# A change to a kernel

A Trainium2 kernel in raw Bass for eight cores. Each change is traced through the code before it is run; then its result is given, and at the end why.

## The inputs

From the reference program:

~~~python
D_MODEL = 1024
BATCH = 1
SEQ = 256
DEPTH = 1
MIX_WIDTH = D_MODEL
FOURIER_WIDTH = D_MODEL // 4
FOURIER_GROUPS = 4
FOURIER_GROUP_DIM = FOURIER_WIDTH // FOURIER_GROUPS
ATTN_WIDTH = MIX_WIDTH - FOURIER_WIDTH
HEAD_DIM = 64
ATTN_HEADS = ATTN_WIDTH // HEAD_DIM
IN_PROJ_WIDTH = FOURIER_WIDTH + 3 * ATTN_WIDTH
DILATED_BRANCHES = ((128, 1), (512, 4), (2048, 16))
Q_BLOCK = 128
ROPE_THETA = 10000.0
NEG_INF = -1e30
PEER_N_KEYS = 128
PEER_N_EXPERTS = PEER_N_KEYS * PEER_N_KEYS
PEER_HEADS = 8
PEER_KEY_DIM = 128
PEER_HALF = PEER_KEY_DIM // 2
PEER_TOPK = 16
TOKEN_CHUNK = 128
LN_EPS = 1e-5
DEEPNORM_ALPHA = (2.0 * DEPTH) ** 0.25
DEEPNORM_BETA = (8.0 * DEPTH) ** -0.25
kernel_name = "hymba_fnet_longnet_peer_encoder"
_drawn_inputs = setup_inputs
def setup_inputs(seed: int = 0) -> dict:
    key = jax.random.key(seed)
    ks = jax.random.split(key, 18)
    d = D_MODEL
    x = _normal(ks[0], (BATCH, SEQ, d), 1.0)
    c = _normal(ks[1], (BATCH, d), 1.0)
    positions = (jnp.arange(SEQ, dtype=jnp.int32)[None, :]
                 + jax.random.randint(ks[2], (BATCH, 1), 0, 1024, dtype=jnp.int32))
    w_ada = _normal(ks[3], (DEPTH, d, 6 * d), 0.2 * d ** -0.5)
    b_ada = _normal(ks[4], (DEPTH, 6 * d), 0.01)
    w_in = _normal(ks[5], (DEPTH, d, IN_PROJ_WIDTH), d ** -0.5)
    b_in = _normal(ks[6], (DEPTH, IN_PROJ_WIDTH), 0.01)
    w_fourier = _normal(ks[7], (DEPTH, FOURIER_GROUPS, FOURIER_GROUP_DIM, FOURIER_GROUP_DIM), FOURIER_GROUP_DIM ** -0.5)
    w_out = _normal(ks[8], (DEPTH, MIX_WIDTH, d), DEEPNORM_BETA * MIX_WIDTH ** -0.5)
    b_out = _normal(ks[9], (DEPTH, d), 0.01)
    ln1_gain = 1.0 + _normal(ks[10], (DEPTH, d), 0.02)
    ln1_bias = _normal(ks[11], (DEPTH, d), 0.02)
    w_peer_q = _normal(ks[12], (DEPTH, d, PEER_HEADS * PEER_KEY_DIM), d ** -0.5)
    peer_subkeys = _normal(ks[13], (DEPTH, PEER_HEADS, 2, PEER_N_KEYS, PEER_HALF), PEER_HALF ** -0.5)
    peer_u = _normal(ks[14], (DEPTH, PEER_N_EXPERTS, d), d ** -0.5)
    peer_v = _normal(ks[15], (DEPTH, PEER_N_EXPERTS, d), DEEPNORM_BETA)
    ln2_gain = 1.0 + _normal(ks[16], (DEPTH, d), 0.02)
    ln2_bias = _normal(ks[17], (DEPTH, d), 0.02)
    return {"x": x, "c": c, "positions": positions,
            "w_ada": w_ada, "b_ada": b_ada, "w_in": w_in, "b_in": b_in,
            "w_fourier": w_fourier, "w_out": w_out, "b_out": b_out,
            "ln1_gain": ln1_gain, "ln1_bias": ln1_bias,
            "w_peer_q": w_peer_q, "peer_subkeys": peer_subkeys,
            "peer_u": peer_u, "peer_v": peer_v,
            "ln2_gain": ln2_gain, "ln2_bias": ln2_bias}
def setup_inputs(seed=0):
    import zlib
    import numpy as np
    out = dict(_drawn_inputs(seed))
    spreads = {}
    factors = {'b_in': 3.024, 'ln2_gain': 2.86, 'ln2_bias': 2.874}
    for name, (base, spread) in spreads.items():
        noise = np.random.default_rng([zlib.crc32(name.encode()), seed]).standard_normal(out[name].shape)
        drawn = base * np.exp(spread * noise) if base else spread * noise
        out[name] = __import__('jax').numpy.asarray(drawn.astype(out[name].dtype))
    for name, factor in factors.items():
        out[name] = (out[name] * factor).astype(out[name].dtype)
    return out
~~~

## The kernel

This version passes the check below. Parts that the changes do not touch are left out, as marked.

~~~python
import math
import numpy as np
import concourse.bass as bass
from concourse import mybir
from contextlib import ExitStack
NCORES = 8
D, S = 1024, 256
KD = D // 128
OWN = S // NCORES
NJ = 128 // OWN
QC = D // NJ
FW, AW, NH, HD = 256, 768, 12, 64
NI = NH // NJ
NEXP, NK, PH, TOPK = 16384, 128, 8, 16
ALPHA = 2.0 ** 0.25
EPS = 1e-5
HEAD = [[2 * j, (8, 10, 9, 11)[j], 2 * j + 1] for j in range(NJ)]
WK, WV, WQ, WF, WEND = 0, AW, 2 * AW, 3 * AW, 3 * AW + FW
PITCH = 4096 + 256
WIN_PITCH, X_PITCH = 2 * WEND + 256, 2 * D + 256
T_MASK, T_SEQ, T_SUM, T_FREQ, T_IOTA, T_END = 0, 64, 192, 256, 288, 304
R_GAIN1, R_BIAS1, R_GAIN2, R_BIAS2, R_END = (n * QC for n in range(5))
R_GATE1, R_BOUT, R_GATE2, R_SPREAD = (n * QC for n in range(4))
R_OPEN_END = R_SPREAD + 128
M_C, M_SCALE1, M_SHIFT1, M_SCALE2, M_SHIFT2, M_VALUE, M_END = 0, 8, 16, 24, 32, 40, 46
K_TABLE, K_WF, K_CHAN, K_SMALL, K_POS, K_END = 0, 304, 432, 560, 608, 616
SLOTS = 9
GATHERS = 2 * TOPK
IDS_AT = (0, 1, 8, 16, 17, 24)
LATE = 2
SPLIT, HALF = 3, QC // 2
KEEP = {**{n: (512, 512) for n in range(GATHERS - 8, GATHERS - 3)}, GATHERS - 3: (512,)}
KEEP_LAST = 256
LOW_DVE = 512
def peer_encoder(nc, x, pack, rows, open_rows, in_bias, ada1, win, wmid, skt,
                 peer_uv, out):
    f32, f32r, i32, u32 = mybir.dt.float32, mybir.dt.float32r, mybir.dt.int32, mybir.dt.uint32
    ALU, ACT, AX = mybir.AluOpType, mybir.ActivationFunctionType, mybir.AxisListType
    with ExitStack() as ctx:
        base = (nc.sbuf_base + 63) // 64 * 64
        top = [0]
        def at(name, word, n, dt=f32):
            return nc.alloc_sbuf_tensor_at(name, [128, n], dt, offset=base + 4 * word)
        def new(name, n, dt=f32):
            top[0] += (n + 7) // 8 * 8
            return at(name, top[0] - (n + 7) // 8 * 8, n, dt)
        def sem(name):
            return ctx.enter_context(nc.semaphore(name))
        SLOT = [9216 * (n // 2) + 4096 * (n % 2) for n in range(8)]
        top[0] = 36864
        piece = [at(f"slot{n}", SLOT[n], 4096 + 1024 * (n % 2)) for n in range(8)]
        experts = at("experts", SLOT[4], SLOTS * 2 * D)
        STAGE = SLOT[7]
        rows4 = at("rows4", STAGE, R_END + NI * HD)
        bias_row = at("bias_row", STAGE + 1216, AW + FW)
        win_hi = [at(f"win_hi{q}", SLOT[2 * q], 2 * 2 * AW, f32r) for q in range(4)]
# ... lines 57 to 67 left out
        h2x = at("h2x", R3, KD * 128)
        prob, probT = new("prob", NI * S), new("probT", NI * S)
        wsel = at("wsel", top[0] - 2 * NI * S, GATHERS * OWN)
        mod2 = at("mod2", top[0] - 2 * NI * S, 2 * QC)
        acc, rope_w = at("acc", top[0] - 2 * NI * S, 512), at("rope_w", top[0] - 2 * NI * S + 512, 192)
        rowq, row_open = new("rowq", R_END), new("row_open", R_OPEN_END)
        xqs, x1, gate1, gate2, tq, hq = (new(n, QC) for n in ("xqs", "x1", "gate1", "gate2", "tq", "hq"))
        ht = at("ht", top[0] - 5 * QC, 2 * 2 * S)
        qr = at("qr", top[0] - 5 * QC, 2 * NI * HD)
        gtn, gt = new("gtn", KD * 64), new("gt", KD * 64)
        cands = at("cands", top[0] - 512, 512)
        mixT, h2T, qpT = new("mixT", KD * OWN), new("h2T", KD * OWN), new("qpT", 2 * 128)
        wcs_mask = new("wcs_mask", 512)
        wcs, mask = wcs_mask[:, 0:256], wcs_mask[:, 256:512]
        ident_t, same_t, group_t = new("ident", 128), new("same", 128), new("group", NJ)
        qz = new("qz", NH * OWN)
        packed = new("packed", K_END)
        const, smalls = packed[:, K_TABLE:K_TABLE + T_END], packed[:, K_SMALL:K_SMALL + M_END]
        wf, chans = packed[:, K_WF:K_WF + 128], packed[:, K_CHAN:K_CHAN + 128]
        poss = packed[:, K_POS:K_POS + 3].bitcast(i32)
        ones = new("ones", 128)
        csil, csilr = new("csil", 8), new("csilr", KD * OWN)
        modc, modc2 = new("modc", 16), new("modc2", 16)
        posf = new("posf", 3)
        rope_t = new("rope_t", 96)
        rope_cs = new("rope_cs", 192)
        stat, stat4 = new("stat", 16), new("stat4", 12 * NJ)
        eps = new("eps", 2)
        smax, ssum = new("smax", 6), new("ssum", 6)
        zt = new("zt", 128)
        subx = at("subx", R2, 512)
        candx = at("candx", R2 + 512, 256)
        onehot = at("onehot", R2 + 768, 256)
        cand8 = at("cand8", R2 + 1024, 64)
        sv, tv = new("sv", 64), new("tv", 32)
        si, tpos = new("si", 64, u32), new("tpos", 32, u32)
        sif, places = new("sif", 64), new("places", 16, u32)
        key_id, ids, lead = new("key_id", 16), new("ids", 32, i32), new("lead", 2)
        late_ids = new("late_ids", 3 * LATE, i32)
        gate, gsum, dots, act_w = new("gate", 32), new("gsum", 4), new("dots", 32), new("act_w", 32)
        assert base + 4 * top[0] <= 229376, top[0]
        PS = ctx.enter_context(nc.psum_tensor("PS", [128, 4096], f32))
        SCORE, PROBT = (7, 2, 5), (4, 1, 3)
        FLIP = (2, 5, 6, 7)
        SUB = ((0, 6), (1, 7))
        def bank(n, a=0, b=512):
            return PS[:, 512 * n + a:512 * n + b]
        group4 = group_t[:, :]
        stat_own, stat_quads = (a.rearrange("p (j b) -> p j b", j=NJ) for a in (stat4[:, 0:6 * NJ], bank(5, 0, 6 * NJ)))
        halves_own = stat4[:, :].rearrange("p (j b) -> p j b", j=NJ)
        halves_quads = bank(5, 0, 12 * NJ)
        ident = ident_t[:, :]
        maskT = const[:, T_MASK:T_MASK + 64].rearrange("p (t n) -> p t n", t=2)
        seq = const[:, T_SEQ:T_SEQ + 128].rearrange("p (t n) -> p t n", t=2)
        seq_sum = const[:, T_SUM:T_SUM + 64]
        same_token = same_t[:, :]
        sel4 = row_open[0:4, R_SPREAD:R_OPEN_END]
        own = same_t[:, 0:OWN]
        freq = const[:, T_FREQ:T_FREQ + 32]
        iota16 = const[:, T_IOTA:T_IOTA + 16]
        hn3 = hn[:, :].rearrange("p (t d) -> p t d", t=2)
        hnT3 = hnT[:, :].rearrange("p (k t) -> p k t", k=KD)
        ht4 = ht[:, :].rearrange("p (b k t) -> p b k t", b=2, k=2)
        hT_hi3 = hT_hi[:, :].rearrange("p (k t) -> p k t", k=KD)
        hT_lo3 = hT_lo[:, :].rearrange("p (k t) -> p k t", k=KD)
        hi3 = [w[:, :].rearrange("p (k n) -> p k n", k=2) for w in win_hi]
        lo3 = [w[:, :].rearrange("p (k n) -> p k n", k=2) for w in win_lo]
        gtn3 = gtn[:, :].rearrange("p (k n) -> p k n", k=KD)
        gt3 = gt[:, :].rearrange("p (k n) -> p k n", k=KD)
        csilr3 = csilr[:, :].rearrange("p (k t) -> p k t", k=KD)
        keys3 = keys[:, :].rearrange("p (t n) -> p t n", t=2)
        keyT3 = keyT[:, :].rearrange("p (n t) -> p n t", n=6)
        vals3 = vals[:, :].rearrange("p (t n) -> p t n", t=2)
        prob3 = prob[:, :].rearrange("p (i k) -> p i k", i=NI)
        probT4 = probT[:, :].rearrange("p (i k q) -> p i k q", i=NI, k=2)
# ... lines 143 to 148 left out
        rope_w4 = rope_w[:, :].rearrange("p (a t f) -> p a t f", a=2, t=3)
        wsel3 = wsel[:, :].rearrange("p (n t) -> p n t", n=GATHERS)
        def row(n):
            return rowq[:, n:n + QC]
        def expert(n):
            return experts[:, 2 * D * (n % SLOTS):2 * D * (n % SLOTS + 1)]
        def expert_u(n):
            return expert(n)[:, 0:D]
        def expert_v(n):
            return expert(n)[:, D:2 * D]
        def expert_in(eng, n):
            eng.wait_ge(in_expert[n % SLOTS], 16 * (n // SLOTS + 1))
        ADA, WIN = [0, 2, 4, 6], [1, 3, 5, 7]
# ... lines 162 to 164 left out
        def mid3(n):
            return piece[n % 8][:, 0:4096].rearrange("p (k n) -> p k n", k=4)
# ... lines 167 to 173 left out
        in_late_v = [[sem(f"in_late_v{n}_{h}") for n in range(LATE)] for h in range(2)]
        stored = sem("stored")
        ones_ok, qz_zero, csil_ok, csilr_ok = sem("ones_ok"), sem("qz_zero"), sem("csil_ok"), sem("csilr_ok")
        pe_rows, rows_ok, hn_ok, pe_hnT, hnT_ok = (
            sem("pe_rows"), sem("rows_ok"), sem("hn_ok"), sem("pe_hnT"), sem("hnT_ok"))
        pe_gt, gtn_ok, pe_wcs, wcs_ok = sem("pe_gt"), sem("gtn_ok"), sem("pe_wcs"), sem("wcs_ok")
        whi_ok, wlo_dve, wlo_pool, hth_ok, htl_ok = (
            sem("whi_ok"), sem("wlo_dve"), sem("wlo_pool"), sem("hth_ok"), sem("htl_ok"))
        var_ok, root_ok, ang_ok, sin_ok = sem("var_ok"), sem("root_ok"), sem("ang_ok"), sem("sin_ok")
        acc_ok, pe_mod, mod_ok, hT_dve, hT_act, gt_ok = (
            sem("acc_ok"), sem("pe_mod"), sem("mod_ok"), sem("hT_dve"), sem("hT_act"), sem("gt_ok"))
# ... lines 185 to 194 left out
        h2x_ok = sem("h2x_ok")
        ms_ok, pe_stats, hq_ok, pe_hqT, h2T_ok = (
            sem("ms_ok"), sem("pe_stats"), sem("hq_ok"), sem("pe_hqT"), sem("h2T_ok"))
        pe_q2, q2_ok, pe_qpT, qpT_ok, pe_sub, pe_hrep = (
            sem("pe_q2"), sem("q2_ok"), sem("pe_qpT"), sem("qpT_ok"), sem("pe_sub"), sem("pe_hrep"))
        ids_ok, late_ok, topv_ok, gexp_ok, dot_ok, gelu_ok, wsel_ok, pe_y = (
            sem("ids_ok"), sem("late_ok"), sem("topv_ok"), sem("gexp_ok"), sem("dot_ok"), sem("gelu_ok"), sem("wsel_ok"), sem("pe_y"))
        pe_late, final_ok = sem("pe_late"), sem("final_ok")
        dve_chain, topk_chain, pool_chain = sem("dve_chain"), sem("topk_chain"), sem("pool_chain")
        block = ctx.enter_context(nc.Block())
        @block.sync
        def _(sp):
            sp.dma_start(hn[0:32, :], x[0:32, 0:2 * D]).then_inc(in_x, 16)
            sp.dma_start(hn[32:128, :], x[32:128, 0:2 * D]).then_inc(in_x, 16)
            sp.dma_start(packed[:, :], pack).then_inc(in_pack, 16)
            for n in (*range(16), PEERQ, PEERQ + 1, GATE2, GATE2 + 1):
                slot = piece[n % 8]
                if n == 7:
                    sp.wait_ge(pe_wcs, 1)
                if n in (8, 10, 12, 14):
                    sp.wait_ge(pe_win, (n - 8) // 2 + 1)
                if n == PEERQ:
                    sp.wait_ge(pe_gate, 1)
                if n == GATE2:
                    sp.wait_ge(pe_z, 1)
                if n in ADA:
                    sp.dma_start(slot[:, :], ada1[n // 2, :, 0:4096]).then_inc(in_piece[n], 16)
                elif n in WIN:
                    sp.dma_start(slot[:, 0:WEND], win[n // 2, :, 0:WEND]).then_inc(in_half[n // 2], 16)
                    sp.dma_start(slot[:, WEND:], win[n // 2, :, WEND:2 * WEND]).then_inc(in_piece[n], 16)
                elif n == PEERQ + 1:
                    sp.dma_start(slot[:, 0:2048], wmid[n - 8, :, 0:2048]).then_inc(in_half[4], 16)
                    sp.dma_start(slot[:, 2048:4096], wmid[n - 8, :, 2048:4096]).then_inc(in_piece[n], 16)
                else:
                    sp.dma_start(slot[:, 0:4096], wmid[n - 8, :, 0:4096]).then_inc(in_piece[n], 16)
                if n == PEERQ + 1:
                    sp.wait_ge(pe_kT, 4)
                    sp.dma_start(skT[:, :], skt).then_inc(in_sk, 16)
            sp.wait_ge(final_ok, 1)
            sp.dma_start(out, hq[:, :]).then_inc(stored, 16)
            sp.wait_ge(stored, 16)
        @block.gpsimd
        def _(pool):
            pool.memset(ident_t[:, :], 1.0).then_inc(ones_pool, 1)
            pool.wait_ge(ones_pool, 1)
            pool.affine_select(ident_t[:, :], ident_t[:, :], [[-1, 128]], ALU.is_equal, 0.0, base=0,
                               channel_multiplier=1).then_inc(ident_ok, 1)
            pool.memset(qz[:, :], 0.0).then_inc(qz_zero, 1)
            count = [0]
            def link(ins):
                count[0] += 1
                ins.then_inc(pool_chain, 1)
                pool.wait_ge(pool_chain, count[0])
            pool.wait_ge(in_pack, 16)
            link(pool.tensor_copy(posf[:, :], poss[:, :]))
            for t in range(3):
                for a in range(2):
                    last = pool.tensor_scalar(rope_w4[:, a, t, :], freq, posf[:, t:t + 1], None, ALU.mult)
            link(last)
            TURN = 2.0 * math.pi
            C1 = 6.28125
            C2 = float(np.float32(np.round((TURN - C1) * 2 ** 21) / 2 ** 21))
            C3 = float(np.float32(TURN - C1 - C2))
            ROUND = 12582912.0
            for a, lead in ((0, 0.25), (1, 0.0)):
# ... lines 260 to 271 left out
            for q in range(4):
                for kk in range(2):
                    pool.wait_ge(whi_ok, 2 * q + kk + 1)
                    c = slice(LOW_DVE, 2 * AW)
                    pool.tensor_tensor(lo3[q][:, kk, c], win3[q][:, kk, c], hi3[q][:, kk, c].bitcast(f32),
                                       ALU.subtract).then_inc(wlo_pool, 1)
            for n in range(GATHERS - LATE):
                if n in IDS_AT:
                    pool.wait_ge(ids_ok, IDS_AT.index(n) + 1)
# ... lines 281 to 288 left out
            for i in range(LATE):
                n = GATHERS - LATE + i
                pool.wait_ge(pe_y, n - SLOTS + 1)
                pool.indirect_dma_start(expert_u(n), None, half_rows,
                                        bass.IndirectOffsetOnAxis(ap=late_ids[:, i:i + 1], axis=0))\
                    .then_inc(in_expert[n % SLOTS], 16)
            for h in range(2):
                for i in range(LATE):
                    c = (1 + h) * LATE + i
                    pool.indirect_dma_start(expert_v(GATHERS - LATE + i)[:, D // 2 * h:D // 2 * h + D // 2], None,
                                            quarter_rows,
                                            bass.IndirectOffsetOnAxis(ap=late_ids[:, c:c + 1], axis=0))\
                        .then_inc(in_late_v[h][i], 16)
        @block.scalar
        def _(act):
# ... lines 304 to 311 left out
            def root():
                roots[0] += 1
                act.wait_ge(var_ok, roots[0])
                act.activation(stat[:, 14:15], stat[:, 13:14], ACT.Sqrt, bias=eps[:, 0:1]).then_inc(root_ok, 1)
            root()
            root()
            act.wait_ge(pe_rows, 1)
            act.activation(rowq[:, :], PS[:, 3072:3072 + R_END], ACT.Copy).then_inc(rows_ok, 1)
            for b in range(4):
                act.wait_ge(pe_hnT, b + 1)
# ... lines 322 to 325 left out
            def upper_weights(q, kk):
                act.wait_ge(acc_ok, q + 1)
                act.wait_ge(*((in_half[q], 16) if kk == 0 else (in_piece[WIN[q]], 16)))
                act.activation(hi3[q][:, kk, :], win3[q][:, kk, 0:2 * AW], ACT.Copy).then_inc(whi_ok, 1)
# ... lines 330 to 356 left out
            for t in range(2):
                act.wait_ge(rope_k, t + 1)
                act.activation(vals3[:, t, :], PS[:, 1536 * t + AW:1536 * t + 2 * AW], ACT.Copy).then_inc(v_ok, 1)
            act.wait_ge(pe_win, 4)
            act.activation(zt[:, :], bank(6, 192, 320), ACT.Copy).then_inc(zt_ok, 1)
# ... lines 362 to 372 left out
                act.activation(probT4[:, i, :, :], bank(PROBT[i], 0, S).rearrange("p (k q) -> p k q", k=2), ACT.Copy)\
                    .then_inc(pT_ok, 1)
            act.activation(eps[:, 1:2], eps[:, 0:1], ACT.Sqrt)
            root()
            root()
            act.wait_ge(pe_mod2, 1)
            act.activation(mod2[:, :], bank(2), ACT.Copy).then_inc(mod2_ok, 1)
            act.wait_ge(h2T_ok, 1)
            act.activation(h2x[:, :].rearrange("p (n j t) -> p n j t", n=KD, j=NJ),
                           h2T[:, :].rearrange("p (n t) -> p n t", n=KD).unsqueeze(2)
                           .to_broadcast([128, KD, NJ, OWN]), ACT.Copy).then_inc(h2x_ok, 1)
            act.wait_ge(pe_q2, 1)
            act.activation(tq[:, :], bank(2, 0, QC), ACT.Copy).then_inc(q2_ok, 1)
            act.wait_ge(pe_qpT, 1)
            act.activation(qpT[:, :], bank(4, 0, 256), ACT.Copy).then_inc(qpT_ok, 1)
            for b in range(2):
                act.wait_ge(topv_ok, b + 1)
                act.activation(gate[:, 16 * b:16 * b + 16], gate[:, 16 * b:16 * b + 16], ACT.Exp,
                               accum_out=gsum[:, b:b + 1]).then_inc(gexp_ok, 1)
            for n in range(GATHERS):
                act.wait_ge(dot_ok, n + 1)
                act.activation(act_w[:, n:n + 1], dots[:, n:n + 1], ACT.Gelu).then_inc(gelu_ok, 1)
            act.activation(eps[:, 1:2], eps[:, 0:1], ACT.Sqrt)
            root()
        @block.vector
        def _(dve):
            count = {}
            def link(ins, signal=None):
                s = dve_chain if signal is None else signal
                count[id(s)] = count.get(id(s), 0) + 1
                ins.then_inc(s, 1)
                dve.wait_ge(s, count[id(s)])
            roots, means = [0], [0]
            def inverse_root():
                roots[0] += 1
                dve.wait_ge(root_ok, roots[0])
                link(dve.reciprocal(stat[:, 15:16], stat[:, 14:15]))
            def normalise_tile(t):
                for n in range(2):
                    link(dve.bn_stats(stat[:, 6 * n:6 * n + 6], hn3[:, t, 512 * n:512 * n + 512]))
                link(dve.bn_aggr(stat[:, 12:14], stat[:, 0:12].rearrange("p (a b) -> p a b", a=2)), var_ok)
                inverse_root()
                if t == 0:
                    dve.wait_ge(pe_xq, 1)
                link(dve.tensor_scalar(hn3[:, t, :], hn3[:, t, :], stat[:, 12:13], stat[:, 15:16],
                                       ALU.subtract, ALU.mult), hn_ok)
            def quad_statistics(src):
                link(dve.bn_stats(stat[:, 0:6], src))
                link(dve.tensor_tensor(stat_own, stat[:, 0:6].unsqueeze(1).to_broadcast([128, NJ, 6]),
                                       group4.unsqueeze(2).to_broadcast([128, NJ, 6]), ALU.mult), ms_ok)
                means[0] += 1
                dve.wait_ge(pe_stats, means[0])
                link(dve.bn_aggr(stat[:, 12:14], stat_quads), var_ok)
            def weigh(q):
                dve.wait_ge(in_piece[ADA[q]], 16)
                if q >= 1:
                    dve.wait_ge(pe_mod, q)
                w = ada3[q]
                link(dve.tensor_scalar(acc[:, :], w[:, 0, :], csil[:, 0:1], None, ALU.mult))
                for k in range(1, KD):
                    link(dve.scalar_tensor_tensor(acc[:, :], w[:, k, :], csil[:, k:k + 1], acc[:, :],
                                                  ALU.mult, ALU.add), acc_ok if k == KD - 1 else None)
            def lower_weights(q, kk):
                dve.wait_ge(whi_ok, 2 * q + kk + 1)
                c = slice(0, LOW_DVE)
                dve.tensor_tensor(lo3[q][:, kk, c], win3[q][:, kk, c], hi3[q][:, kk, c].bitcast(f32),
                                  ALU.subtract).then_inc(wlo_dve, 1)
            def rotate(src, dst, tmp, n, t):
                s3, d3 = (a.rearrange("p (n two f) -> p n two f", two=2, f=32) for a in (src, dst))
                t3 = tmp.rearrange("p (n two f) -> p n two f", two=2, f=32)
                cs, sn = (rope_cs4[:, a, t, :].unsqueeze(1).to_broadcast([128, n, 32]) for a in range(2))
                dve.tensor_tensor(t3[:, :, 0, :], s3[:, :, 1, :], sn, ALU.mult)
                dve.tensor_tensor(t3[:, :, 1, :], s3[:, :, 0, :], sn, ALU.mult)
                dve.tensor_tensor(d3[:, :, 0, :], s3[:, :, 0, :], cs, ALU.mult)
                link(dve.tensor_tensor(d3[:, :, 1, :], s3[:, :, 1, :], cs, ALU.mult))
                link(dve.tensor_tensor(d3[:, :, 0, :], d3[:, :, 0, :], t3[:, :, 0, :], ALU.subtract))
                return dve.tensor_tensor(d3[:, :, 1, :], d3[:, :, 1, :], t3[:, :, 1, :], ALU.add)
# ... lines 450 to 454 left out
            dve.wait_ge(csil_ok, 1)
            dve.tensor_copy(csilr3, csil[:, :].unsqueeze(2).to_broadcast([128, KD, OWN])).then_inc(csilr_ok, 1)
            dve.wait_ge(ident_ok, 1)
            dve.tensor_reduce(group_t[:, :], ident.rearrange("p (j t) -> p j t", j=NJ), AX.X, ALU.add)
            link(dve.tensor_reduce(own, ident.rearrange("p (j t) -> p t j", j=NJ), AX.X, ALU.add))
            link(dve.tensor_copy(same_t[:, OWN:].rearrange("p (j t) -> p j t", j=NJ - 1),
                                 own.unsqueeze(1).to_broadcast([128, NJ - 1, OWN])), same_ok)
            for q in range(4):
                weigh(q)
# ... lines 464 to 491 left out
            for t in range(2):
                link(rotate(PS[:, 1536 * t:1536 * t + AW], keys3[:, t, :], prob[:, :], NH, t), rope_k)
            for n, b, after in ((0, 0, 2), (4, 3, 4)):
                dve.wait_ge(pe_kT, after)
# ... lines 496 to 537 left out
            def signal(ins):
                done[0] += 1
                ins.then_inc(topk_chain, 1)
                return done[0]
            def each(op, lists, after):
                n = []
                for a, one in enumerate(lists):
                    if after:
                        dve.wait_ge(topk_chain, after[a])
                    n.append(signal(op(*one)))
                return n
            def first8(lists):
                n = each(lambda v, x, best, where: dve.max(best[:, 0:8], v), lists, None)
                n = each(lambda v, x, best, where: dve.max_index(where[:, 0:8], best[:, 0:8], v), lists, n)
                dve.wait_ge(topk_chain, n[-1])
            def next8(lists):
                n = each(lambda v, x, best, where: dve.match_replace(x, best[:, 0:8], v, -3.0e38), lists, None)
                n = each(lambda v, x, best, where: dve.max(best[:, 8:16], x), lists, n)
                n = each(lambda v, x, best, where: dve.max_index(where[:, 8:16], best[:, 8:16], x), lists, n)
                dve.wait_ge(topk_chain, n[-1])
            def sums(b, cand, width):
                n0 = 32 * b
                c3 = cand.rearrange("p (a b) -> p a b", a=width)
                link(dve.tensor_tensor(c3, sv[:, n0:n0 + width].unsqueeze(2).to_broadcast([128, width, width]),
                                       sv[:, n0 + 16:n0 + 16 + width].unsqueeze(1).to_broadcast([128, width, width]),
                                       ALU.add))
            def experts_of(b, r0, where, width):
# ... lines 565 to 570 left out
                o4 = onehot[:, 0:16 * width].rearrange("p (s n a) -> p s n a", s=2, a=width)
                link(dve.tensor_tensor(o3, places[:, :].unsqueeze(2).to_broadcast([128, 16, width]),
                                       iota16[:, 0:width].unsqueeze(1).to_broadcast([128, 16, width]), ALU.is_equal))
                link(dve.tensor_tensor(o4, o4, which.unsqueeze(2).to_broadcast([128, 2, 8, width]), ALU.mult))
                link(dve.tensor_reduce(key_id[:, :], o3, AX.X, ALU.add))
                link(dve.scalar_tensor_tensor(ids[:, 16 * b + r0 + skip:16 * b + r0 + 8], key_id[:, skip:8], float(NK),
                                              key_id[:, 8 + skip:16], ALU.mult, ALU.add), ids_ok)
            sub_x = subx[:, :].rearrange("p (n k) -> p n k", n=4)
            for b in range(2):
                n0, r = 32 * b, slice(16 * b, 16 * b + 16)
                dve.wait_ge(pe_sub, b + 1)
                halves = [(bank(SUB[b][s], 0, NK), sub_x[:, 2 * b + s, :], sv[:, n0 + 16 * s:n0 + 16 * s + 16],
# ... lines 583 to 594 left out
                experts_of(b, 8, tpos[:, 16 * b + 8:16 * b + 16], TOPK)
            last_ids = ids[:, GATHERS - LATE:GATHERS]
            dve.tensor_scalar(late_ids[:, 0:LATE], last_ids, 2.0, None, ALU.mult)
            dve.tensor_scalar(late_ids[:, LATE:2 * LATE], last_ids, 4.0, 2.0, ALU.mult, ALU.add)
            link(dve.tensor_scalar(late_ids[:, 2 * LATE:3 * LATE], last_ids, 4.0, 3.0, ALU.mult, ALU.add), late_ok)
            for b in range(2):
                r = slice(16 * b, 16 * b + 16)
                link(dve.tensor_scalar(gate[:, r], tv[:, r], tv[:, 16 * b:16 * b + 1], None, ALU.subtract), topv_ok)
            dve.wait_ge(gexp_ok, 2)
# ... lines 604 to 609 left out
            def dot(n):
                expert_in(dve, n)
                u = expert_u(n)
                dve.tensor_tensor_reduce(out=u, in0=u, in1=PS[:, 2048:3072], scale=1.0, scalar=0.0, op0=ALU.mult,
                                         op1=ALU.add, accum_out=dots[:, n:n + 1]).then_inc(dot_ok, 1)
            def select(n):
                dve.wait_ge(gelu_ok, n + 1)
                dve.tensor_scalar(wsel3[:, n, :], own, act_w[:, n:n + 1], gate[:, n:n + 1], ALU.mult, ALU.mult)\
                    .then_inc(wsel_ok, 1)
            for n in range(GATHERS - LATE):
                if n == 4:
                    dve.wait_ge(pe_gate, 2)
                    link(dve.tensor_scalar(gate2[:, :], bank(3, 0, QC), 1.0, None, ALU.add))
                    link(dve.tensor_scalar(x1[:, :], x1[:, :], ALPHA, None, ALU.mult))
                dot(n)
                select(n)
            dve.wait_ge(pe_y, GATHERS - SPLIT)
            link(dve.tensor_tensor(hq[:, :], bank(2, 0, QC), gate2[:, :], ALU.mult))
            link(dve.tensor_tensor(x1[:, :], x1[:, :], hq[:, :], ALU.add))
            for n in range(GATHERS - LATE, GATHERS):
                dot(n)
                if n > GATHERS - LATE:
                    select(n - 1)
            select(GATHERS - 1)
            for h in range(2):
                c = slice(HALF * h, HALF * h + HALF)
                dve.wait_ge(pe_late, h + 1)
                link(dve.tensor_tensor(hq[:, c], bank(h, 0, HALF), gate2[:, c], ALU.mult))
                link(dve.tensor_tensor(x1[:, c], x1[:, c], hq[:, c], ALU.add))
                link(dve.bn_stats(stat[:, 6 * h:6 * h + 6], x1[:, c]))
            link(dve.tensor_tensor(halves_own, stat[:, 0:12].unsqueeze(1).to_broadcast([128, NJ, 12]),
                                   group4.unsqueeze(2).to_broadcast([128, NJ, 12]), ALU.mult), ms_ok)
            dve.wait_ge(pe_stats, 3)
            link(dve.bn_aggr(stat[:, 12:14], halves_quads.rearrange("p (a b) -> p a b", b=6)), var_ok)
            link(dve.scalar_tensor_tensor(x1[:, :], x1[:, :], stat[:, 12:13], row(R_GAIN2), ALU.subtract, ALU.mult))
            inverse_root()
            dve.scalar_tensor_tensor(hq[:, :], x1[:, :], stat[:, 15:16], row(R_BIAS2), ALU.mult, ALU.add)\
                .then_inc(final_ok, 1)
        @block.tensor
        def _(pe):
            mm = pe.matmul
            def flip(dst, src):
                return pe.transpose(dst, src, ident)
            def quad(n, a=0, j=0):
                return PS[32 * j:32 * j + 32, 512 * n + a:512 * n + a + QC]
            pe.wait_ge(ones_ok, 1)
            pe.wait_ge(in_bias_row, 16)
            for t in range(2):
                for n in range(0, AW, 512):
                    e = min(n + 512, AW)
                    mm(PS[:, 1536 * t + n:1536 * t + e], ones[0:1, :], bias_row[0:1, n:e], start=True, stop=False,
                       skip_group_check=True)
            pe.wait_ge(in_pack, 16)
            pe.wait_ge(ident_ok, 1)
            pe.wait_ge(in_rows, 16)
            pe.wait_ge(in_open, 16)
            for n in range(0, R_END, 512):
                last = mm(PS[:, 3072 + n:3072 + n + 512], sel4, rows4[0:4, n:n + 512], start=True, stop=True)
            last.then_inc(pe_rows, 1)
            pe.wait_ge(ident_ok, 1)
            pe.wait_ge(in_x, 32)
            for j in range(NJ):
                last = mm(PS[32 * j:32 * j + 32, 2560:2560 + QC], ident[0:32, 0:32], hn3[0:32, 0, QC * j:QC * j + QC],
                          start=True, stop=True)
            last.then_inc(pe_xq, 1)
            for t in range(2):
# ... lines 676 to 685 left out
            pe.wait_ge(hnT_ok, 4)
            mm(bank(6, 0, NI * HD), sel4, rows4[0:4, R_END:R_END + NI * HD], start=True, stop=False,
               skip_group_check=True)
            for n in range(2):
                mm(bank(6, 192 + 64 * n, 256 + 64 * n), bias_row[0:1, AW + 128 * n:AW + 128 * n + 128],
                   const[0:1, T_SUM:T_SUM + 64], start=False, stop=False, skip_group_check=True)
            for h0 in (0, 64):
                for n in range(2):
                    for c in range(2):
                        mm(PS[h0:h0 + 64, 2560 + 128 * n + 64 * c:2624 + 128 * n + 64 * c],
                           chans[h0:h0 + 64, 64 * c:64 * c + 64], wf[h0:h0 + 64, 64 * n:64 * n + 64],
                           start=True, stop=True)
            for j in range(NJ):
                for t in range(2):
                    last = mm(PS[32 * j:32 * j + 32, 2816 + 128 * t:2944 + 128 * t], maskT[:, t, :], ident,
                              start=True, stop=True)
            last.then_inc(pe_wcs, 1)
            def mod_columns(q):
                pe.wait_ge(acc_ok, q + 1)
                for a in range(4):
                    last = mm(bank(7, 4 * q + a, 4 * q + a + 1), acc[:, 128 * a:128 * a + 128], ones[:, 0:1],
                              start=True, stop=True)
                last.then_inc(pe_mod, 1)
            mod_columns(0)
            for k in range(KD):
                for t in range(2):
                    last = mm(bank(2, 64 * k, 64 * k + 64), hn3[:, t, 128 * k:128 * k + 128], seq[:, t, :],
                              start=t == 0, stop=t == 1)
            last.then_inc(pe_gt, 1)
            for q in range(4):
                w, end = win3[q], q == 3
                def tokens(kk, ns):
                    for t in range(2):
                        for n in ns:
                            tok, c = slice(128 * t, 128 * t + 128), slice(512 * n, 512 * n + 512)
                            k = 2 * q + kk
                            products = ((hT_hi3, hi3[q]), (hT_hi3, lo3[q]), (hT_lo3, hi3[q]))
                            for i, (h, weights) in enumerate(products):
                                last = mm(bank(3 * t + n), h[:, k, tok], weights[:, kk, c],
                                          start=n == 2 and k == 0 and i == 0, stop=k == KD - 1 and i == 2,
                                          skip_group_check=True)
                    return last
                for kk in range(2):
# ... lines 729 to 731 left out
                    for j in range(NJ):
                        c0 = WQ + NI * HD * j
                        last = mm(PS[32 * j:32 * j + 32, 3072:3072 + NI * HD], ht4[:, q % 2, kk, 0:OWN],
                                  w[:, kk, c0:c0 + NI * HD], start=False, stop=end and kk == 1,
                                  skip_group_check=True)
                    if end and kk == 1:
                        last.then_inc(pe_q, 1)
# ... lines 739 to 778 left out
            def by_cond(k):
                return csilr3[:, k, :]
            def key_pairs(pairs, b, tiles):
                for n in pairs:
                    for t in tiles:
                        last = flip(bank(b, (n % 2) * S + 128 * t, (n % 2) * S + 128 * t + 128),
                                    keys3[:, t, 128 * n:128 * n + 128])
                last.then_inc(pe_kT, 1)
# ... lines 787 to 814 left out
            for i in range(NI):
# ... lines 816 to 818 left out
                last.then_inc(pe_pT, 1)
            mm(bank(5, QC, 2 * QC), sel4, row_open[0:4, R_BOUT:R_BOUT + QC], start=True, stop=False,
               skip_group_check=True)
            for i in range(NI):
                pe.wait_ge(pT_ok, i + 1)
                for j in range(NJ):
                    h = HEAD[j][i]
                    p0, c0 = 64 * (h % 2), 32 * (h // 2)
                    for k in range(2):
                        last = mm(PS[p0:p0 + 64, c0:c0 + 32], vals3[:, k, HD * h:HD * h + HD],
                                  probT4[:, i, k, 32 * j:32 * j + 32], start=k == 0, stop=k == 1)
            last.then_inc(pe_av, 1)
            pe.wait_ge(mixa_ok, 1)
            pe.wait_ge(mix_ok, 1)
            quad_product(OUT, lambda k: mixT3[:, k, :], 5, QC, pe_z, opened=True)
            def stats_of_quads(n):
                pe.wait_ge(ms_ok, n)
                pe.wait_ge(same_ok, 1)
                mm(stat_quads, same_token, stat_own, start=True, stop=True).then_inc(pe_stats, 1)
            quad_product(SCALE2, by_cond, 2, 0, chunks=range(3))
            stats_of_quads(1)
# ... lines 840 to 847 left out
            for b in range(2):
                last = flip(bank(1, 256 + 128 * b, 384 + 128 * b), hq[:, 128 * b:128 * b + 128])
            last.then_inc(pe_hqT, 1)
            pe.wait_ge(h2T_ok, 1)
            for k in range(KD):
# ... lines 853 to 856 left out
                for j in range(NJ):
                    last = mm(quad(2, 0, j), h2T4[:, k % 2, k // 2, :],
                              mid3(PEERQ + k // 4)[:, k % 4, QC * j:QC * j + QC], start=k == 0, stop=k == KD - 1)
            last.then_inc(pe_q2, 1)
# ... lines 861 to 866 left out
            for b in range(2):
                for s in range(2):
                    for j in range(NJ):
                        c0 = 512 * SUB[b][s]
                        last = mm(PS[32 * j:32 * j + 32, c0:c0 + NK],
                                  qpT[64 * s:64 * s + 64, 128 * b + 32 * j:128 * b + 32 * j + 32],
                                  skT3[64 * s:64 * s + 64, 2 * j + b, :], start=True, stop=True)
                last.then_inc(pe_sub, 1)
            pe.wait_ge(h2x_ok, 1)
            for k in range(KD):
                n = 4 * (k % 2) + k // 2
                last = flip(PS[:, 2048 + 128 * k:2048 + 128 * k + 128], h2x[:, 128 * n:128 * n + 128])
            last.then_inc(pe_hrep, 1)
            quad_product(GATE2, by_cond, 3, 0, pe_gate, R_GATE2)
            def keep_at_work(widths):
                for width in widths:
                    mm(bank(7, 0, width), ident, packed[:, 0:width], start=True, stop=True)
            for n in range(GATHERS - SPLIT):
                pe.wait_ge(wsel_ok, n + 1)
                expert_in(pe, n)
                v = expert_v(n).rearrange("p (h j c) -> p h j c", h=2, j=NJ)
                for j in range(NJ):
                    last = mm(quad(2, 0, j).rearrange("p (h c) -> p h c", h=2), wsel3[:, n, :], v[:, :, j, :],
                              start=n == 0, stop=n == GATHERS - SPLIT - 1)
                last.then_inc(pe_y, 1)
                keep_at_work(KEEP.get(n, ()))
            def half_product(n, h):
                for j in range(NJ):
                    c0 = D // 2 * h + HALF * j
                    last = mm(PS[32 * j:32 * j + 32, 512 * h:512 * h + HALF], wsel3[:, n, :], expert_v(n)[:, c0:c0 + HALF],
                              start=n == GATHERS - SPLIT, stop=n == GATHERS - 1)
                return last
            n = GATHERS - SPLIT
            pe.wait_ge(wsel_ok, n + 1)
            expert_in(pe, n)
            half_product(n, 0)
            half_product(n, 1).then_inc(pe_y, 1)
            keep_at_work(KEEP[n])
            for h in range(2):
                for i in range(LATE):
                    n = GATHERS - LATE + i
                    pe.wait_ge(wsel_ok, n + 1)
                    pe.wait_ge(in_late_v[h][i], 16)
                    last = half_product(n, h)
                last.then_inc(pe_late, 1)
            keep_at_work((KEEP_LAST,))
            pe.wait_ge(ms_ok, 3)
            mm(halves_quads, same_token, stat4[:, :], start=True, stop=True).then_inc(pe_stats, 1)
def constant_table(core):
    tab = np.zeros((128, T_END), np.float64)
    token = (OWN * core + np.arange(S)) % S
    own = OWN * core + np.arange(OWN)
    off = token[None, :] - own[:, None]
    n = np.zeros(off.shape)
    for window, dil in ((128, 1), (512, 4), (2048, 16)):
        n += (off % dil == 0) & (np.abs(off) <= window // 2)
    mask = np.where(n > 0, np.log(np.maximum(n, 1)), -1e30) * HD ** 0.5
    tab[:, T_MASK:T_MASK + 64] = mask.reshape(OWN, 2, 128).transpose(2, 1, 0).reshape(128, 64)
    ang = 2 * np.pi * ((token[:, None] * (OWN * core + np.arange(OWN))[None, :]) % S) / S
    both = np.concatenate([np.cos(ang), -np.sin(ang)], 1) / math.sqrt(S * HD)
    tab[:, T_SEQ:T_SEQ + 128] = both.reshape(2, 128, 64).transpose(1, 0, 2).reshape(128, 128)
    tab[:, T_SUM:T_SUM + 64] = both.sum(0)[None, :]
    tab[:, T_FREQ:T_FREQ + 32] = (np.float32(10000.0) ** (-np.arange(32, dtype=np.float32) / np.float32(32)))
    tab[:, T_IOTA:T_IOTA + 16] = np.arange(16)
    return tab.astype(np.float32)
def channel_table():
    c = np.arange(64)
    ang = 2 * np.pi * (np.outer(c, c) % 64) / 64
    return np.tile(np.concatenate([np.cos(ang), np.sin(ang)], 1), (2, 1)).astype(np.float32)
def kernel(x, c, positions, w_ada, b_ada, w_in, b_in, w_fourier, w_out, b_out, ln1_gain, ln1_bias, w_peer_q,
           peer_subkeys, peer_u, peer_v, ln2_gain, ln2_bias):
    import concourse.bacc as bacc
# ... lines 939 to 944 left out
    def columns(v):
        return v.reshape(KD, 128).T
    def pairs(v):
        return v.reshape(NJ, 2, 128).transpose(2, 1, 0).reshape(128, KD)
# ... lines 949 to 970 left out
    shared = {"rows": rows, "open_rows": open_rows, "in_bias": in_bias,
              "ada1": ada1, "win": win, "wmid": wmid, "skt": skt,
              "peer_uv": np.ascontiguousarray(np.concatenate(
                  [peer_u[0], peer_v[0].reshape(NEXP, NJ, 2, HALF).transpose(0, 2, 1, 3).reshape(NEXP, D)], 1))}
    in_maps = []
    for core in range(NCORES):
        token = (OWN * core + np.arange(S)) % S
        own = slice(OWN * core, OWN * core + OWN)
        xr = np.ascontiguousarray(x[0][token].reshape(2, 128, D).transpose(1, 0, 2)).reshape(128, 2 * D)
        xr = np.concatenate([xr, np.zeros((128, X_PITCH - 2 * D), np.float32)], 1)
        pos = np.ascontiguousarray(np.concatenate(
            [positions[0][token].reshape(2, 128).T, np.tile(positions[0, own], NJ)[:, None]], 1))
# ... lines 983 to 991 left out
    args = [nc.dram_tensor(n, in_maps[0][n].shape, mybir.dt.from_np(in_maps[0][n].dtype), kind="ExternalInput").ap()
            for n in names]
    out = nc.dram_tensor("out", (128, QC), mybir.dt.float32, kind="ExternalOutput").ap()
# ... lines 995 to 999 left out
~~~

## The check

Each version is built for the chip and then run in the instruction-level simulator with its race detector on. The run must end, and the outputs must be finite and agree with the reference within bounds. A version can fail by a data race, a semaphore race, a deadlock, NaN or inf, wrong values, a read of memory that it has not written, or a refusal by the build. The simulator fills memory that was never written with NaN and refuses most reads of bytes that still belong to an earlier tile.

## Change 1, to the kernel above

~~~diff
--- before.py
+++ after.py
@@ -29,7 +29,7 @@
 IDS_AT = (0, 1, 8, 16, 17, 24)
 LATE = 2
 SPLIT, HALF = 3, QC // 2
-KEEP = {**{n: (512, 512) for n in range(GATHERS - 8, GATHERS - 3)}, GATHERS - 3: (512,)}
+KEEP = {**{n: (512, 512) for n in range(GATHERS - 8, GATHERS - 3)}, GATHERS - 3: (512, 512, 512)}
 KEEP_LAST = 256
 LOW_DVE = 512
 def peer_encoder(nc, x, pack, rows, open_rows, in_bias, ada1, win, wmid, skt,
@@ -91,7 +91,7 @@
         posf = new("posf", 3)
         rope_t = new("rope_t", 96)
         rope_cs = new("rope_cs", 192)
-        stat, stat4 = new("stat", 16), new("stat4", 12 * NJ)
+        stat, stat4 = new("stat", 16), new("stat4", 6 * NJ)
         eps = new("eps", 2)
         smax, ssum = new("smax", 6), new("ssum", 6)
         zt = new("zt", 128)
@@ -114,8 +114,7 @@
             return PS[:, 512 * n + a:512 * n + b]
         group4 = group_t[:, :]
         stat_own, stat_quads = (a.rearrange("p (j b) -> p j b", j=NJ) for a in (stat4[:, 0:6 * NJ], bank(5, 0, 6 * NJ)))
-        halves_own = stat4[:, :].rearrange("p (j b) -> p j b", j=NJ)
-        halves_quads = bank(5, 0, 12 * NJ)
+        halves_quads = PS[:, 512 * 3:512 * (3 + NJ)].rearrange("p (j n) -> p j n", j=NJ)[:, :, 0:12]
         ident = ident_t[:, :]
         maskT = const[:, T_MASK:T_MASK + 64].rearrange("p (t n) -> p t n", t=2)
         seq = const[:, T_SEQ:T_SEQ + 128].rearrange("p (t n) -> p t n", t=2)
@@ -231,8 +230,8 @@
                     sp.wait_ge(pe_kT, 4)
                     sp.dma_start(skT[:, :], skt).then_inc(in_sk, 16)
             sp.wait_ge(final_ok, 1)
-            sp.dma_start(out, hq[:, :]).then_inc(stored, 16)
-            sp.wait_ge(stored, 16)
+            sp.dma_start(out[:, 0:HALF], hq[:, 0:HALF]).then_inc(stored, 16)
+            sp.wait_ge(stored, 32)
         @block.gpsimd
         def _(pool):
             pool.memset(ident_t[:, :], 1.0).then_inc(ones_pool, 1)
@@ -394,6 +393,8 @@
                 act.activation(act_w[:, n:n + 1], dots[:, n:n + 1], ACT.Gelu).then_inc(gelu_ok, 1)
             act.activation(eps[:, 1:2], eps[:, 0:1], ACT.Sqrt)
             root()
+            act.wait_ge(final_ok, 2)
+            act.dma_start(out[:, HALF:QC], hq[:, HALF:QC]).then_inc(stored, 16)
         @block.vector
         def _(dve):
             count = {}
@@ -636,15 +637,15 @@
                 dve.wait_ge(pe_late, h + 1)
                 link(dve.tensor_tensor(hq[:, c], bank(h, 0, HALF), gate2[:, c], ALU.mult))
                 link(dve.tensor_tensor(x1[:, c], x1[:, c], hq[:, c], ALU.add))
-                link(dve.bn_stats(stat[:, 6 * h:6 * h + 6], x1[:, c]))
-            link(dve.tensor_tensor(halves_own, stat[:, 0:12].unsqueeze(1).to_broadcast([128, NJ, 12]),
-                                   group4.unsqueeze(2).to_broadcast([128, NJ, 12]), ALU.mult), ms_ok)
+                link(dve.bn_stats(stat[:, 6 * h:6 * h + 6], x1[:, c]), ms_ok)
             dve.wait_ge(pe_stats, 3)
-            link(dve.bn_aggr(stat[:, 12:14], halves_quads.rearrange("p (a b) -> p a b", b=6)), var_ok)
+            link(dve.bn_aggr(stat[:, 12:14], halves_quads), var_ok)
             link(dve.scalar_tensor_tensor(x1[:, :], x1[:, :], stat[:, 12:13], row(R_GAIN2), ALU.subtract, ALU.mult))
             inverse_root()
-            dve.scalar_tensor_tensor(hq[:, :], x1[:, :], stat[:, 15:16], row(R_BIAS2), ALU.mult, ALU.add)\
-                .then_inc(final_ok, 1)
+            for h in range(2):
+                c = slice(HALF * h, HALF * h + HALF)
+                dve.scalar_tensor_tensor(hq[:, c], x1[:, c], stat[:, 15:16], row(R_BIAS2)[:, c], ALU.mult, ALU.add)\
+                    .then_inc(final_ok, 1)
         @block.tensor
         def _(pe):
             mm = pe.matmul
@@ -910,8 +911,11 @@
                     last = half_product(n, h)
                 last.then_inc(pe_late, 1)
             keep_at_work((KEEP_LAST,))
-            pe.wait_ge(ms_ok, 3)
-            mm(halves_quads, same_token, stat4[:, :], start=True, stop=True).then_inc(pe_stats, 1)
+            pe.wait_ge(ms_ok, 4)
+            for j in range(NJ):
+                last = mm(bank(3 + j, 0, 12), same_t[32 * j:32 * j + 32, :],
+                          stat[32 * j:32 * j + 32, 0:12], start=True, stop=True)
+            last.then_inc(pe_stats, 1)
 def constant_table(core):
     tab = np.zeros((128, T_END), np.float64)
     token = (OWN * core + np.arange(S)) % S
~~~

### Trace

1. The hunks in order.
 - `KEEP[29]` goes from one matmul of width 512 to three, all into bank 7.
 - `stat4` shrinks from 48 to 24 words.
 - `halves_own` goes. `halves_quads` becomes a strided view of banks 3, 4, 5 and 6, 12 columns each, shape [128, 4, 12].
 - SP stores `out[:, 0:HALF]` only and waits for `stored` 32.
 - ACT waits for `final_ok` 2 and stores `out[:, HALF:QC]`, adding 16 to `stored`.
 - DVE: each half's `bn_stats` now signals `ms_ok`, the masked multiply goes, `bn_aggr` takes the new view, and the last operation is split into two halves, each incrementing `final_ok`.
 - PE: waits for `ms_ok` 4, then issues four matmuls with K=32, one per quad, into banks 3 to 6, with one `pe_stats` increment on the last.

2. `KEEP`. GATHERS = 32, so the key is 29, and `n = GATHERS - SPLIT` = 29 finds the tuple (512, 512, 512). Each matmul is `mm(bank(7, 0, width), ident, packed[:, 0:width], ...)`: 512 fp32 columns make exactly one 2 KiB bank. `packed` has 616 words, so 0:512 is inside it. Could anyone still read bank 7? Its last printed readers are the top-k lists of `SUB[1]`, and the same bank was already overwritten from n = 24 on. More writes by the same engine add no new pair.

3. `stat4` at 24 words. The remaining printed use is `stat4[:, 0:6 * NJ]` = 0:24, exactly its size; `stat4[:, :]` in the old final matmul and in `halves_own` are both removed. SBUF use falls, so the later tensors placed by `new` only move down, each by the same 24 words. No `at(... top[0] - ...)` alias is declared after it in the printed lines, so no alias pair shifts apart.

4. Shape of the view. `PS[:, 1536:3584]` has 2048 columns; split by j=4 it is [128, 4, 512], and `[:, :, 0:12]` gives [128, 4, 12]. Element (j, c) is at word 512·(3+j)+c, which is `bank(3 + j, 0, 12)`. Writer and reader agree for j = 0 (word 1536), j = 2 (word 2560) and j = 3 (word 3072).

5. Are the values the same? `own` reduces the identity over j, so `own[p, t]` = 1 where p mod 32 = t, and `same_t` repeats it four times: `same_t[p, m]` = 1 where p ≡ m mod 32. For j = 1, partitions 32 to 63 contract: output m receives `stat[32 + m mod 32, 0:12]`. That is quad 1's statistics for m's token, on all 128 partitions. The old code multiplied by `group4` to place the same 12 numbers in column block j, with zeros elsewhere, and summed over 128 partitions. The values are identical up to exact additions of zero. The order (j, half, 6) is kept too.

6. `bn_aggr` input. Formerly the flat 48 columns were viewed as [8, 6]; now they are [4, 12] with a row step of 512. Does a last dim of 12 change the meaning? Records stay six consecutive words, two per row, in the same sequence, and `stat_quads` shows a 3-D PSUM view in use. An aggregate that walks the elements in order gets the same eight records. How the builder checks a last dim of 12 is not in the printed lines and the Trainium skill does not say; this stays a small residual risk. Reading across banks is not new: `dot` reads `PS[:, 2048:3072]`, two banks, and the Trainium skill's advanced-details page says one instruction may read several PSUM banks. Only one tensor input is in PSUM.

7. Are K=32 tiles at partitions 0, 32, 64, 96 legal, and do they collide in PSUM? The tensor-engine page of the Trainium skill allows row tiles at 0/32/64/96 and says matmuls complete in program order; both operands of matmul j start at 32·j. The PSUM page warns that different row tiles writing one bank × quadrant collide. Here j = 0..3 write banks 3, 4, 5, 6, one each, so the warning is met. `last.then_inc(pe_stats, 1)` on j = 3 therefore covers all four.

8. Previous users of banks 3 to 6.
 - Bank 3: `gate2` reads it at n == 4 inside `link`.
 - Banks 4 and 5: `dot(n)` reads `PS[:, 2048:3072]` for every n to 31. Could dot(31) overlap the new writes? `dot_ok` 32 lets ACT run gelu 31, `gelu_ok` 32 lets DVE run `select(31)`, and PE passes `pe.wait_ge(wsel_ok, n + 1)` with n = 31 before `pe_late`. All dots are complete by then.
 - Bank 6: the lists of `SUB[0]` are read in the top-k, chained by `topk_chain` waits, before any `select`. ACT's `zt` read is from `pe_win` 4, far earlier.
 No reader is left unordered, and `start=True` makes each bank's value fresh.

9. `ms_ok` counts. Two earlier increments come from `quad_statistics`: old waits of 3 on both `ms_ok` and `pe_stats` agree with that. Now h = 0 makes 3 and h = 1 makes 4; `link` keeps its per-semaphore count, so DVE itself waits for 3 and then 4. PE waits for 4, hence both halves of `stat[:, 0:12]` are written. `pe_stats` still rises by one, to 3, which DVE awaits. Is there a cycle? h = 1 needs `pe_late` 2, which PE issues before it waits for `ms_ok` 4. None.

10. `stat` while PE reads it: after h = 1 DVE waits for `pe_stats` 3 before writing `stat[:, 12:14]`. ACT's `root` writes column 14 only after `var_ok`. No write meets the read of 0:12.

11. Final halves. c is 0:128, then 128:256; `row(R_BIAS2)[:, c]` is a slice of an AP 256 wide. `x1` and `stat[:, 15:16]` were finished by `link`. All inputs start at partition 0. The two operations touch disjoint `hq` columns. Can `final_ok` 1 come from the second half? Both increments come from VectorE, whose queue is strict FIFO per the Trainium skill, so the first increment is h = 0's. SP reads 0:128 after it, while DVE writes 128:256: disjoint.

12. ACT store. It waits for `final_ok` 2, so columns 128:256 are there. It sits after the last `root()`, whose `root_ok` DVE needs, so no cycle arises. Plain DMA from ACT is legal.

13. `stored` is shared by two DMAs in flight on two queues. The DMA page warns that an intermediate value does not tell which landed. The only wait is 32, the total of 16 + 16, so neither DMA alone can meet it, and the order of arrival does not matter. The destination columns of `out` are disjoint and cover 0:256.

14. Weighing. Nothing found fails. The riskiest new access is PE overwriting banks 4 and 5, which `dot` reads; `pe.wait_ge(wsel_ok, n + 1)` for n = 31 closes it. The remaining doubts are the builder's view of `bn_aggr` with a last dim of 12 and the semaphore shared by two queues, whose single full-sum wait is sound. The forecast is a pass.

Verdict before the run: it passes the check (chance of passing: 84 in 100).

### Result

The version passed the check.

## Why change 1 passed

A near version failed with a data race:

~~~text
PsumBankConflict: PSUM bank conflict (core 0): PE WRITE(PS) and the earlier PE WRITE(PS) both use PSUM bank 5, partitions 0-31, and nothing orders them: the earlier instruction is PE instruction #717 and engine PE is only synchronized with PE instructions through #715. PSUM collision: two Tensor Engine matmuls from different row tiles (stationary operands at SBUF partitions 0 and 32, tiling mode 32x128) write the same PSUM bank quadrant (partitions 0-127 and 0-127) without ordering. The PE array runs different row tiles of one tiling mode concurrently; on trn2 this is NRT error 1004 (PSUM_COLLISION) at 4 or more fp32 columns per matmul and silently wrong sums at 1-2 columns.
[cut]
~~~

From that version to this one:

~~~diff
--- before.py
+++ after.py
@@ -115,5 +115,5 @@
         group4 = group_t[:, :]
         stat_own, stat_quads = (a.rearrange("p (j b) -> p j b", j=NJ) for a in (stat4[:, 0:6 * NJ], bank(5, 0, 6 * NJ)))
-        halves_quads = bank(5, 0, 12 * NJ)
+        halves_quads = PS[:, 512 * 3:512 * (3 + NJ)].rearrange("p (j n) -> p j n", j=NJ)[:, :, 0:12]
         ident = ident_t[:, :]
         maskT = const[:, T_MASK:T_MASK + 64].rearrange("p (t n) -> p t n", t=2)
@@ -640,5 +640,5 @@
                 link(dve.bn_stats(stat[:, 6 * h:6 * h + 6], x1[:, c]), ms_ok)
             dve.wait_ge(pe_stats, 3)
-            link(dve.bn_aggr(stat[:, 12:14], halves_quads.rearrange("p (a b) -> p a b", b=6)), var_ok)
+            link(dve.bn_aggr(stat[:, 12:14], halves_quads), var_ok)
             link(dve.scalar_tensor_tensor(x1[:, :], x1[:, :], stat[:, 12:13], row(R_GAIN2), ALU.subtract, ALU.mult))
             inverse_root()
@@ -914,5 +914,5 @@
             pe.wait_ge(ms_ok, 4)
             for j in range(NJ):
-                last = mm(halves_quads[:, 12 * j:12 * j + 12], same_t[32 * j:32 * j + 32, :],
+                last = mm(bank(3 + j, 0, 12), same_t[32 * j:32 * j + 32, :],
                           stat[32 * j:32 * j + 32, 0:12], start=True, stop=True)
             last.then_inc(pe_stats, 1)
~~~

The riskiest place is the four matmuls that replace one. Each has K=32, with operands `same_t[32 * j:32 * j + 32, :]` and `stat[32 * j:32 * j + 32, 0:12]`, so they sit on four different row tiles, and no wait stands between them. The Trainium skill's PSUM page says that different row tiles may not write one bank at the same time. The line that keeps this right is `mm(bank(3 + j, 0, 12), ...)`: j = 0 to 3 write banks 3, 4, 5 and 6, one each, and `halves_quads` reads the same words back as a [128, 4, 12] view.

The near version wrote `halves_quads[:, 12 * j:12 * j + 12]` with `halves_quads = bank(5, 0, 12 * NJ)`. Disjoint columns did not help. The message names bank 5, two PE writes, stationary operands at partitions 0 and 32, and tiling mode 32x128: the matmuls of j = 0 and j = 1. At 12 fp32 columns the message and the skill page both give error 1004 on trn2 (not run on a chip).

The old code was safe because one matmul with K=128 wrote all 48 columns. The earlier users of banks 4 and 5, the `dot` reads, are finished before PE passes its wait for `wsel_ok` 32.

The trace in hindsight. The forecast was right. Step 7 decided it: it counted one bank per row tile and cited the row-tile rule that the near version breaks. Step 8 closed the `dot` reads of banks 4 and 5 with the `wsel_ok` wait, and placed `gate2`'s read of bank 3 and the top-k reads of bank 6 earlier in VectorE's program, and ACT's `zt` read far earlier.

Step 3 is right for the printed lines: no `at(... top[0] - ...)` alias is declared after `stat4`, and `subx` and its neighbours are placed from `R2`, so nothing shifts apart.

The doubt in step 6, whether `bn_aggr` takes rows of 12, was left to the builder; the pass settles that the build and simulator accept it with right values, not what a chip does. The shared `stored` semaphore also passed, with its single wait for the full 32.

To carry over. When one full matmul is split into K=32 matmuls at different start partitions, check that row tiles with nothing ordering them write different PSUM banks or quadrants; disjoint columns of one bank quadrant are not enough.
